# A change to a kernel

A Trainium2 kernel in Tile. Each change is traced through the code before it is run; then its result is given, and at the end why.

## The inputs

From the reference program:

~~~python
D_MODEL = 1024
BATCH = 1
SEQ = 2048
DEPTH = 1
DEC_BATCH = 1
DEC_SEQ = 32
PAST_LEN = 1024
CHUNK = 64
GDN_HEAD_DIM = 128
GDN_WIDTH = D_MODEL // 2
GDN_HEADS = GDN_WIDTH // GDN_HEAD_DIM
GDN_CONV = 4
QKV_COLS = 3 * GDN_WIDTH
S5_WIDTH = D_MODEL // 4
S5_GROUP = 16
S5_GROUPS = S5_WIDTH // S5_GROUP
S5_STATE = 64
CC_WIDTH = D_MODEL - GDN_WIDTH - S5_WIDTH
CC_KERNEL = 31
FFN_HIDDEN = -(-8 * D_MODEL // (3 * 256)) * 256
PLE_DIM = 256
OFF_Z = QKV_COLS
OFF_BA = OFF_Z + GDN_WIDTH
OFF_S5 = OFF_BA + 2 * GDN_HEADS
OFF_CC = OFF_S5 + S5_WIDTH
IN_COLS = OFF_CC + 2 * CC_WIDTH
kernel_name = 'hybrid_streaming_gdn_s5_conformer_step'
F32 = jnp.float32
_first_inputs = setup_inputs
_narrow_inputs = setup_inputs
~~~

The reference program's inputs, by name, type and shape:

~~~text
x_prompt: float32 [1, 2048, 1024]
x_sample: float32 [1, 32, 1024]
p_prompt: float32 [1, 1, 2048, 256]
p_sample: float32 [1, 1, 32, 256]
state_gdn: float32 [1, 1, 4, 128, 128]
state_gdn_conv: float32 [1, 1, 3, 1536]
state_s5: float32 [1, 1, 16, 64, 2]
state_conv: float32 [1, 1, 30, 256]
norm_mix: float32 [1, 1024]
w_in: float32 [1, 1024, 2824]
gdn_conv_w: float32 [1, 4, 1536]
gdn_a_log: float32 [1, 4]
gdn_dt_bias: float32 [1, 4]
gdn_norm: float32 [1, 128]
s5_lam_re: float32 [1, 16, 64]
s5_lam_im: float32 [1, 16, 64]
s5_log_dt: float32 [1, 16]
s5_b_re: float32 [1, 16, 64, 16]
s5_b_im: float32 [1, 16, 64, 16]
s5_c_re: float32 [1, 16, 16, 64]
s5_c_im: float32 [1, 16, 16, 64]
s5_d: float32 [1, 256]
s5_glu_w: float32 [1, 256, 256]
s5_glu_b: float32 [1, 256]
cc_dw_w: float32 [1, 31, 256]
cc_dw_b: float32 [1, 256]
cc_ln_g: float32 [1, 256]
cc_ln_b: float32 [1, 256]
w_out: float32 [1, 1024, 1024]
norm_ffn: float32 [1, 1024]
ffn_w1: float32 [1, 1024, 2816]
ffn_w3: float32 [1, 1024, 2816]
ffn_w2: float32 [1, 2816, 1024]
pe_w: float32 [1, 256, 1024]
pe_gate_w: float32 [1, 1024, 1024]
norm_final: float32 [1024]
~~~

## The kernel

This version passes the check below. Parts that the changes do not touch are left out, as marked.

~~~python
import math
from contextlib import ExitStack, contextmanager
import concourse.bass as bass
import concourse.tile as tile
from concourse import mybir
from concourse._compat import with_exitstack
F32 = mybir.dt.float32
F32R = mybir.dt.float32r
AF = mybir.ActivationFunctionType
ALU = mybir.AluOpType
AX = mybir.AxisListType
PSUM = bass.MemoryType.PSUM
DRAM = bass.MemoryType.DRAM
P = 128
TS = 32
BLK = 512
KD = 8
HID = 22
NH = 4
SB = 32
RR = 4
L5 = 8
TAPS = 31
NG = 4
HX = 8
WB = 3
STAGE = {"A": 7168, 0: 9216}
TWO_PI = 2.0 * math.pi
MAGIC = 12582912.0
def chunks_of(n):
    c = -(-n // 512)
    w = n // c
    return [(i * w, w) for i in range(c)]
def pieces(c0, cn, hist):
    out = []
    a, b = c0, min(c0 + cn, BLK)
    if a < b:
        out.append((0, hist + a, b - a))
    a, b = max(c0, BLK), c0 + cn
    if a < b:
        out.append((a - c0, hist + BLK + hist + (a - BLK), b - a))
    return out
class Ctx:
    pass
def rsqrt_cols(G, pool, v, shape, tag):
# ... lines 46 to 50 left out
    y = pool.tile([P, fl], F32, tag=tag + "y", name="rsy")[:n]
    t = pool.tile([P, fl], F32, tag=tag + "t", name="rst")[:n]
    o = pool.tile([P, fl], F32, tag=tag + "o", name="rso")[:n]
# ... lines 54 to 58 left out
def split_scaled(G, hi, lo, src, g):
    nc = G.nc
    nc.scalar.activation(hi, src, AF.Copy, scale=g)
    nc.vector.scalar_tensor_tensor(lo, src, g, hi.bitcast(F32), op0=ALU.mult, op1=ALU.subtract)
def load_weight(G, src, K, name, key):
    nc = G.nc
    shp = [P] + (list(K) if isinstance(K, tuple) else [K]) + [P]
    with G.first():
        wr = G.wraw.tile(shp, F32, tag="wr", name=f"wr_{name}")
        nc.sync.dma_start(wr, src)
        wh = G.whi.tile(shp, F32R, tag="wh", name=f"wh_{name}")
        wl = G.wlo.tile(shp, F32R, tag="wl", name=f"wl_{name}")
        kept = G.low.get((name, key))
        if kept is not None:
            nc.sync.dma_start(wl.bitcast(F32), kept)
        nc.scalar.activation(wh, wr, AF.Copy)
        if kept is None:
            e = nc.vector if name == "w3" else nc.gpsimd
            e.tensor_tensor(wl, wr, wh.bitcast(F32), op=ALU.subtract)
            if G.NB > 1:
                kept = G.dd.tile(shp, F32, tag=f"lo_{name}{key}", name=f"lo_{name}{key}")
                G.low[(name, key)] = kept
                nc.sync.dma_start(kept, wl.bitcast(F32))
    return wh, wl
def dense(G, pool, tag, w, xh, xl, ks, c0, cn, start=True, stop=True, ps=None):
    nc = G.nc
    wh, wl = w
    if ps is None:
        ps = pool.tile([P, 512], F32, tag=tag, name="ps_d")
    K = len(ks)
    G.step(3 * K * cn)
    with G.later():
        _dense(nc, ps, wh, wl, xh, xl, ks, K, c0, cn, start, stop)
    return ps
def _dense(nc, ps, wh, wl, xh, xl, ks, K, c0, cn, start, stop):
    for p_, (a, x) in enumerate(((wh, xh), (wl, xh), (wh, xl))):
        for i, k in enumerate(ks):
            nc.tensor.matmul(ps[:, :cn], a[:, i, :], x(k)[:, c0:c0 + cn],
                             start=start and p_ == 0 and i == 0, stop=stop and p_ == 2 and i == K - 1)
def bcast_cols(G, pool, tag, cols, n, dst):
    nc = G.nc
    nw = n // P
    for w0 in range(0, nw, 4):
        m = min(4, nw - w0)
        ps = pool.tile([P, 512], F32, tag=tag, name="ps_bc")
# ... lines 104 to 106 left out
    if n % P:
        ps = pool.tile([P, 512], F32, tag=tag, name="ps_bc")
        nc.tensor.transpose(ps[:, :P], cols[:, nw:nw + 1].to_broadcast([P, P]), G.ident)
        nc.scalar.activation(dst[:, nw * P:n], ps[:, P - n % P:P], AF.Copy)
def rms_bcast(G, pool, pspool, tag, ssum, n, dst, rest=False):
# ... lines 112 to 114 left out
    ps = pspool.tile([P, 512], F32, tag=tag, name="ps_ss")
# ... lines 116 to 119 left out
    v = pool.tile([P, 16], F32, tag="rms_v", name="rms_v")
    nc.vector.tensor_scalar(v[:, :nw], ps[:, :nw], 1.0 / (KD * P), 1e-6, op0=ALU.mult, op1=ALU.add)
    if tl and rest:
        nc.tensor.matmul(ps[:tl, 32:33], ssum[:, n - tl:n], G.ones[:, :1], start=True, stop=True)
        vt = pool.tile([P, 1], F32, tag="rms_vt", name="rms_vt")
# ... lines 125 to 130 left out
def cmul(nc, tmp, ore, oim, are, aim, bre, bim, eng=None):
    e = eng or nc.vector
    t0, t1, t2, t3 = tmp
    e.tensor_tensor(t0, are, bre, op=ALU.mult)
    e.tensor_tensor(t1, aim, bim, op=ALU.mult)
    e.tensor_tensor(t2, are, bim, op=ALU.mult)
    e.tensor_tensor(t3, aim, bre, op=ALU.mult)
    e.tensor_tensor(ore, t0, t1, op=ALU.subtract)
    e.tensor_tensor(oim, t2, t3, op=ALU.add)
def exp_cols(G, pool, out, x, n, w, tag, em1=None):
    V = G.nc.vector
    def t(nm, dt=F32):
        return pool.tile([P, w], dt, tag=tag + nm, name="ex" + nm)[:n]
# ... lines 144 to 165 left out
def s5_init(G, A, tp, pspool):
    nc = G.nc
    V = nc.vector
    C = Ctx()
    cp = tp
    def t8(name, w=8):
        return tp.tile([P, w], F32, tag=name, name=name)
    def ld(ap, shape, name, pool=tp):
        t = pool.tile(shape, F32, tag=name, name=name)
        nc.sync.dma_start(t, ap)
        return t
# ... lines 177 to 194 left out
    E = ee[:, :8]
# ... lines 196 to 210 left out
    def horner(coef, name):
        p = t8(name)
        V.tensor_scalar(p, y2, coef[-1], None, op0=ALU.mult)
        for c in reversed(coef[:-1]):
            V.scalar_tensor_tensor(p, p, c, y2, op0=ALU.add, op1=ALU.mult)
        return p
# ... lines 217 to 227 left out
    Lre = tp.tile([P, 9, 8], F32, tag="Lre", name="Lre")
    Lim = tp.tile([P, 9, 8], F32, tag="Lim", name="Lim")
# ... lines 230 to 233 left out
    q = [tp.tile([P, 32], F32, tag=f"q{i}", name=f"q{i}") for i in range(4)]
# ... lines 235 to 260 left out
    big = [tp.tile([P, 8, 144], F32, tag=f"big{i}", name=f"big{i}") for i in range(4)]
    sh = [P, 8, 16]
    Bre = tp.tile(sh, F32, tag="Bre", name="Bre")
    Bim = tp.tile(sh, F32, tag="Bim", name="Bim")
# ... lines 265 to 267 left out
    C.Hre = cp.tile([P, 8, 9, 16], F32, tag="Hre", name="Hre")
    C.nHim = cp.tile([P, 8, 9, 16], F32, tag="nHim", name="nHim")
    Pre = tp.tile([P, 8, 8, 16], F32, tag="Pre", name="Pre")
    Pim = tp.tile([P, 8, 8, 16], F32, tag="Pim", name="Pim")
# ... lines 272 to 282 left out
    for nm, src in (("PTre", Pre), ("PTim", Pim)):
        d = cp.tile([P, 8, P], F32, tag=nm, name=nm)
        for j0 in (0, 4):
            pt = pspool.tile([P, 512], F32, tag="pc", name="ps_pt")
# ... lines 287 to 290 left out
    kg = tp.tile([16, 16, 8, 16], F32, tag="kg", name="kg")
    kgv = kg.rearrange("p (j h) l c -> p j h l c", h=2)
    for j0 in (0, 4):
        for h in range(2):
            hs = slice(h * 64, h * 64 + 64)
            pt = pspool.tile([P, 512], F32, tag="pc", name="ps_kg")
# ... lines 297 to 301 left out
    dd = tp.tile([16, 16, 16], F32, tag="dd", name="dd")
    V.tensor_tensor(dd, G.ident[:16, None, :16].to_broadcast([16, 16, 16]), d16[:, :, None].to_broadcast([16, 16, 16]), op=ALU.mult)
    V.tensor_tensor(kg[:, :, 0], kg[:, :, 0], dd, op=ALU.add)
    C.Toep = cp.tile([P, 16, P], F32, tag="Toep", name="Toep")
# ... lines 306 to 309 left out
    NC = G.UB * BLK // L5
    W = NC + TS // L5
    C.fre = cp.tile([P, 8, W], F32, tag="fre", name="fre")
    C.fim = cp.tile([P, 8, W], F32, tag="fim", name="fim")
# ... lines 314 to 320 left out
    m = 1
    while m < NC:
        s3 = [P, 8, m]
        tmp = [x.rearrange("p a b -> p (a b)")[:, :8 * m].rearrange("p (a b) -> p a b", a=8) for x in big]
# ... lines 325 to 338 left out
    C.rho = G.cp.tile([P, 8], F32, tag="rho_c", name="rho_c")
    V.tensor_copy(C.rho, rho)
    C.rt = {}
    for w in (NC, W):
        t = cp.tile([P, 8, w], F32, tag=f"big{2 + (w == W)}", name=f"rt{w}")
# ... lines 344 to 348 left out
    for nm, src in (("PTre", C.PT[0]), ("PTim", C.PT[1]), ("Toep", C.Toep), ("fre", C.fre), ("fim", C.fim), (f"rt{NC}", C.rt[NC]), (f"rt{W}", C.rt[W])):
        d = G.dd.tile(list(src.shape), F32, tag="s5" + nm, name="s5" + nm)
        G.s5c[nm] = d
        nc.sync.dma_start(d, src)
    d = G.dd.tile([P, 8, 2, P], F32, tag="s5G", name="s5G")
# ... lines 354 to 357 left out
    G.rho = C.rho
def s5_unit(G, A, u, wp, pspool):
    nc = G.nc
    V = nc.vector
    last = u == G.NU - 1
    NC = G.UB * BLK // L5
    NCT = NC + (TS // L5 if last else 0)
# ... lines 365 to 367 left out
    S1 = None if last else G.kp.tile([P, 8, 2], F32, tag="s5x", name="s5x")
    fin = [wp.tile([P, 8, 2], F32, tag=f"fin{i}", name=f"fin{i}") for i in range(2)] if last else None
    gq = wp.tile([P, 2, n], F32, tag="gq", name="gq")
    glu_w = wp.tile([P, 2, 256], F32, tag="glu", name="glu")
    nc.sync.dma_start(glu_w, A.glu_w)
    for jq in range(4):
        js = slice(jq * 2, jq * 2 + 2)
        def ld(nm, shape, src, tag=None):
            t = wp.tile(shape, F32, tag="c_" + (tag or nm), name="c_" + nm)
            nc.sync.dma_start(t, src)
            return t
        ug = wp.tile([P, 4, NCT], F32, tag="ug", name="ug")
        for l in range(L5):
            nc.sync.dma_start(ug[l * 16:(l + 1) * 16], us[7 - l][jq * 64:(jq + 1) * 64].rearrange("(g ch) c -> ch g c", ch=16))
        PT = wp.tile([P, 2, 2, P], F32, tag="c_G", name="c_PT")
# ... lines 383 to 388 left out
        yield 3
        w = [wp.tile([P, 2, NCT], F32, tag=f"w{i}", name=f"w{i}") for i in range(2)]
        tm = [wp.tile([P, 2, NCT], F32, tag=f"tm{i}", name=f"tm{i}") for i in range(4)]
        for j0 in (0,):
            pv = []
            for ri in range(2):
                p_ = pspool.tile([P, 512], F32, tag="pc", name="ps_v")
                for j in range(j0, j0 + 2):
                    for h in range(2):
                        nc.tensor.matmul(p_[h * 64:(h + 1) * 64, (j - j0) * NCT:(j - j0 + 1) * NCT],
                                         PT[:, ri, j, h * 64:(h + 1) * 64], ug[:, 2 * j + h, :], start=True, stop=True)
                pv.append(p_[:, :2 * NCT].rearrange("p (j c) -> p j c", j=2))
            s = slice(j0, j0 + 2)
# ... lines 402 to 408 left out
        X = [wp.tile([P, 2, NC + 1], F32, tag=f"X{h}", name=f"X{h}") for h in range(2)]
        XD = [wp.tile([P, 2, TS // L5 + 1], F32, tag=f"XD{h}", name=f"XD{h}") for h in range(2)] if last else None
        half = [slice(0, 64), slice(64, 128)]
        sc = []
        for i in range(2):
            starts = [(X, 0, X0)] + ([(XD, NC, G.st5)] if last else [])
            for XX, c, x0 in starts:
# ... lines 416 to 421 left out
                c4 = wp.tile([P, 2], F32, tag="c4", name="c4")
# ... lines 423 to 441 left out
        yield 4
        ys = wp.tile([P, 4, NCT], F32, tag="ys", name="ys")
        ysv = ys.rearrange("p (j h) c -> p j h c", h=2)
        for j0 in (0,):
            for h in range(2):
                p_ = pspool.tile([P, 512], F32, tag="pc", name="ps_y")
                for j in range(j0, j0 + 2):
                    g = 2 * j + h
                    o = p_[:, (j - j0) * NCT:(j - j0 + 1) * NCT]
                    for cs, XX in [(slice(0, NC), X)] + ([(slice(NC, NCT), XD)] if last else []):
                        nc.tensor.matmul(o[:, cs], Toep[:, g], ug[:, g, cs], start=True, stop=False)
                        nc.tensor.matmul(o[:, cs], Gm[:, j, h], XX[h][:, j, 0:cs.stop - cs.start], start=False, stop=True)
                nc.scalar.activation(ysv[:, j0:j0 + 2, h], p_[:, :2 * NCT].rearrange("p (j c) -> p j c", j=2), AF.Copy)
        if jq % 2 == 0:
            yd = G.dp.tile([L5, P, NCT], F32, tag="yd", name="yd")
# ... lines 457 to 459 left out
        if jq % 2 == 0:
            continue
        jh = jq // 2
        yf = wp.tile([P, n], F32, tag="yf", name="yf")
        nc.sync.dma_start(yf.rearrange("p (s c) -> p s c", s=L5), yd.rearrange("s p c -> p s c"))
        t = wp.tile([P, n], F32, tag="gu", name="gu")
# ... lines 466 to 469 left out
        nc.scalar.activation(yf, yf, AF.Copy, scale=0.25)
        V.scalar_tensor_tensor(gq[:, jh], t, 1.0, yf, op0=ALU.add, op1=ALU.mult)
        yield 1 if jh == 0 else 5
    spc = 512 // NCT
    for j in range(2):
        yb = wp.tile([P, n], F32, tag="yf", name="yb")
        for s0 in range(0, L5, spc):
            s1 = min(s0 + spc, L5)
            c0, cn = s0 * NCT, (s1 - s0) * NCT
            p_ = pspool.tile([P, 512], F32, tag="pc", name="ps_glu")
            for k in range(2):
                nc.tensor.matmul(p_[:, :cn], glu_w[:, k, j * P:(j + 1) * P], gq[:, k, c0:c0 + cn], start=k == 0, stop=k == 1)
            t = wp.tile([P, n], F32, tag="gu", name="gu2")
# ... lines 483 to 486 left out
            yield 1
        for i in range(G.UB):
            b = u * G.UB + i
            nc.sync.dma_start(G.mixT[b][:, 4 + j], yb[:, i * BLK:i * BLK + G.ns[b]])
    if last:
        nc.sync.dma_start(A.s5_p, fin[0])
        nc.sync.dma_start(A.s5_s, fin[1])
    G.s5x = S1
class PhaseA:
    def __init__(self, G, A, ctx):
        self.G, self.A = G, A
        nc = G.nc
        V = nc.vector
        E = lambda name, bufs=1, **k: ctx.enter_context(G.tc.tile_pool(name=name, bufs=bufs, side="left", reuse_waits="tile", **k))
        self.wp = E("aw", 2)
        self.xp = E("ax", 12)
        cp = E("ac")
        def const(nm, shp, src):
            t = cp.tile(shp, F32, tag=nm, name=nm)
            nc.sync.dma_start(t, src)
            return t
        self.gm = const("gmix", [P, KD], A.norm_mix)
        self.cw = G.cw
        wr = G.wraw.tile([P, KD, 8], F32, tag="wr", name="wr_ba")
        nc.sync.dma_start(wr, A.w_ba)
        self.wba = cp.tile([P, KD, 16], F32R, tag="wba", name="wba")
        nc.scalar.activation(self.wba[:, :, 0:8], wr, AF.Copy)
        nc.gpsimd.tensor_tensor(self.wba[:, :, 8:16], wr, self.wba[:, :, 0:8].bitcast(F32), op=ALU.subtract)
        self.tails = cp.tile([P, 12, 3], F32, tag="tails", name="tails")
        nc.gpsimd.memset(self.tails, 0.0)
        self.taild = const("taild", [P, 12, 3], A.st_gconv)
    def conv(self, m, jj, b, hf, hl, bc, n, last, t0):
        G, A, wp = self.G, self.A, self.wp
        nc = G.nc
        V = nc.vector
        tails, taild, cw = self.tails, self.taild, self.cw
        w = load_weight(G, A.w_in[m], KD, "qkv", m)
        W = BLK + (3 + TS if last else 0)
        raw = wp.tile([P, W + 3], F32, tag="raw", name="raw")
# ... lines 526 to 538 left out
        acc = wp.tile([P, W], F32, tag="gacc", name="gacc")
# ... lines 540 to 542 left out
        th = wp.tile([P, W], F32, tag="gth", name="gth", bufs=1)
# ... lines 544 to 548 left out
    def block(self, b):
        G, A, wp = self.G, self.A, self.wp
        nc = G.nc
        V = nc.vector
        last = b == G.NB - 1
        t0 = b * BLK
        n = BLK + (TS if last else 0)
        ks = list(range(KD))
        hh, hl = [], []
        ssum = wp.tile([P, n], F32, tag="ssum", name="ssum", bufs=1)
        for k in ks:
            xk = wp.tile([P, n], F32, tag="xk" if b else ("xk", "raw", "gacc")[k % 3], name="xk")
            nc.sync.dma_start(xk, A.xT[:, k, t0:t0 + n])
            a = self.xp.tile([P, n], F32R, tag="ah", name="hh")
            c = self.xp.tile([P, n], F32R, tag="al", name="hl")
# ... lines 564 to 568 left out
            else:
                sq = wp.tile([P, n], F32, tag="sq", name="sq", bufs=1)
                nc.scalar.activation(sq, xk, AF.Square)
                (V if b == 0 else nc.gpsimd).tensor_tensor(ssum, ssum, sq, op=ALU.add)
        bc = wp.tile([P, n], F32, tag="bc", name="bc", bufs=1)
        rc, rt = rms_bcast(G, wp, G.psN, "pn", ssum, n, None, rest=True)
        hf = lambda k: hh[k]
        hl_ = lambda k: hl[k]
        fb = wp.tile([16, n], F32, tag="gacc", name="fb")
        for c0, cn in chunks_of(n):
            p_ = G.psD.tile([P, 512], F32, tag="pd", name="ps_d")
            with G.later():
                for k in ks:
                    nc.tensor.matmul(p_[:16, :cn], self.wba[:, k], hh[k][:, c0:c0 + cn], start=k == 0, stop=False)
# ... lines 583 to 586 left out
        for j in range(2):
            w = load_weight(G, A.w_in[16 + j], KD, "u5", j)
            ur = wp.tile([P, n], F32, tag="raw", name="u5r")
            for c0, cn in chunks_of(n):
# ... lines 591 to 593 left out
        with G.later():
            bcast_cols(G, G.psN, "pn", rc, n, bc)
            pb = G.psN.tile([P, 512], F32, tag="pn", name="ps_ba")
# ... lines 597 to 601 left out
            ba = wp.tile([P, 4, 8], F32, tag="ba", name="ba")
            bl = wp.tile([P, 5, 8], F32, tag="bl", name="bl")
# ... lines 604 to 606 left out
            if last:
                bad = wp.tile([TS, 1, 8], F32, tag="bad", name="bad", bufs=1)
# ... lines 609 to 616 left out
        for j, ur in enumerate(urs):
            u = wp.tile([P, L5, n // L5], F32, tag="gacc", name="u5")
            V.tensor_tensor(u, ur.rearrange("p (c s) -> p s c", s=L5), bc.rearrange("p (c s) -> p s c", s=L5), op=ALU.mult)
            co = (b % G.UB) * BLK // L5
            nc.sync.dma_start(G.us[b // G.UB][:, j * P:(j + 1) * P, co:co + n // L5].rearrange("s p c -> p s c"), u)
        for j in range(2):
            wg = load_weight(G, A.w_in[20 + j], KD, "ccg", j)
            wa = load_weight(G, A.w_in[18 + j], KD, "cca", j)
            xc = wp.tile([P, n], F32, tag="raw", name="xc")
            for c0, cn in chunks_of(n):
                cs = slice(c0, c0 + cn)
                pg = dense(G, G.psD, "pd", wg, hf, hl_, ks, c0, cn)
                th = wp.tile([P, n], F32, tag="gacc", name="cgth")[:, cs]
# ... lines 630 to 634 left out
            nc.sync.dma_start(G.xcd[b][:, j, 30:30 + n], xc)
            if not last:
                nc.sync.dma_start(G.xcd[b + 1][:, j, 0:30], xc[:, BLK - 30:BLK])
        for h in range(NH):
            self.conv(4 + h, 2 * h, b, hf, hl_, bc, n, last, t0)
            self.conv(h, 2 * h + 1, b, hf, hl_, bc, n, last, t0)
        for h in range(NH):
            self.conv(8 + h, 8 + h, b, hf, hl_, bc, n, last, t0)
        with G.later():
            for g in gs:
                for _ in g:
                    pass
        for h in range(NH):
            w = load_weight(G, A.w_in[12 + h], KD, "z", h)
            zz = wp.tile([P, n], F32, tag="gacc", name="zz")
# ... lines 650 to 653 left out
            th = wp.tile([P, n], F32, tag="gth", name="zth", bufs=1)
# ... lines 655 to 660 left out
def gates(G, A, wp, pspool, ba, w0, shp, tag, T):
    nc = G.nc
    V = nc.vector
    nt, nw = shp[0], shp[1]
    sh = [nt, nw, 4]
    N = nw * 4
    def tl(name):
        return wp.tile([P, nw, 4], F32, tag=tag + name, name=name)[:nt]
    f = lambda t, r=nt: t[:r, w0:w0 + nw].rearrange("p w h -> p (w h)")
    bt = tl("g_b")
    nc.scalar.activation(bt, ba[:, :, 0:4], AF.Tanh, scale=0.5)
# ... lines 672 to 676 left out
    V.tensor_scalar(ex, ex, -1.0, -80.0, op0=ALU.mult, op1=ALU.max)
    fx = lambda t: t.rearrange("p w h -> p (w h)")
    exp_cols(G, wp, fx(ex), fx(ex), nt, N, tag + "e")
    z = tl("g_z")
# ... lines 681 to 696 left out
    ps = pspool.tile([P, 512], F32, tag="pn", name="ps_gc")
    nc.tensor.matmul(ps[:nt, 0:N], G.triu[:nt, :nt], g2, start=True, stop=True)
    nc.tensor.matmul(ps[:, 128:128 + N], G.ones[:nt, :], g2, start=True, stop=True)
    V.tensor_copy(f(T.gc), ps[:nt, 0:N])
    V.tensor_scalar(f(T.ngc), ps[:nt, 0:N], -1.0, None, op0=ALU.mult)
# ... lines 702 to 706 left out
def conformer_block(G, A, b, wp, pspool):
    nc = G.nc
    V = nc.vector
# ... lines 710 to 712 left out
    W = BLK + (30 + TS if last else 0)
    xc = wp.tile([P, 2, W + 30], F32, tag="xc", name="xc")
# ... lines 715 to 724 left out
    acc = wp.tile([P, 2, W], F32, tag="cacc", name="cacc")
# ... lines 726 to 733 left out
    tk = wp.tile([P, 5, 256], F32, tag="ctk", name="ctk")
    mv = wp.tile([P, 5, 2], F32, tag="cmv", name="cmv")
    for w, o in enumerate(offs):
        p_ = pspool.tile([P, 512], F32, tag="pc", name="ps_ct")
# ... lines 738 to 740 left out
        st = wp.tile([P, 6], F32, tag="cst", name="cst")
# ... lines 742 to 745 left out
    ve = wp.tile([P, 5], F32, tag="cve", name="cve")
    V.tensor_scalar(ve[:, :nw], mv[:, :nw, 1], 1e-5, None, op0=ALU.add)
    rs = rsqrt_cols(G, wp, ve[:, :nw], [P, nw], "cln")
    nm = wp.tile([P, 5], F32, tag="cnm", name="cnm")
    V.scalar_tensor_tensor(nm[:, :nw], mv[:, :nw, 0], -1.0, rs, op0=ALU.mult, op1=ALU.mult)
    yield 2
    pj = [pspool.tile([P, 512], F32, tag="pc", name=f"ps_cf{j}") for j in range(2)]
    pd = pspool.tile([P, 512], F32, tag="pc", name="ps_cfd") if last else None
# ... lines 754 to 758 left out
    for j in range(2):
        xn = wp.tile([P, n], F32, tag="cxn", name="cxn")
# ... lines 761 to 763 left out
        th = wp.tile([P, n], F32, tag="cth", name="cth")
# ... lines 765 to 767 left out
def gdn_group(G, A, sp, pspool, T, tw, nt, nw, S, b, c_out):
    nc = G.nc
    V = nc.vector
# ... lines 771 to 773 left out
    kq = sp.tile([P, 8, nn], F32, tag="kq", name="kq", bufs=1)
    vf = sp.tile([P, NH, nn], F32, tag="vf", name="vf", bufs=1)
    if b in G.raw:
        c0 = c_out + (3 if c_out >= BLK else 0)
        raws = [sp.tile([P, 4, nn + 3], F32, tag=tg, name="raw" + tg, bufs=1) for tg in ("AQ", "X", "XT")]
# ... lines 779 to 781 left out
        for i, dst in enumerate((kq[:, 0:4], kq[:, 4:8], vf)):
# ... lines 783 to 788 left out
            th = sp.tile([P, 4, nn], F32, tag="U", name="cth", bufs=1)
# ... lines 790 to 796 left out
    pn_ = pspool.tile([P, 512], F32, tag="pm", name="ps_nrm")
    ss3 = pn_[:nt, :nw * NH].rearrange("p (w h) -> p w h", w=nw)
    sq = sp.tile([P, NH, nn], F32, tag="U", name="qsq", bufs=1)
# ... lines 800 to 803 left out
    se = sp.tile([P, 2, nw, NH], F32, tag="se", name="se", bufs=1)[:nt]
    V.tensor_scalar(se[:, 1], ss3, 1e-6, None, op0=ALU.add)
    br2 = sp.tile([P, nw, NH], F32, tag="br", name="br2")[:nt]
    U = sp.tile([P, nh, nt], F32, tag="U", name="U", bufs=1)[:nt]
    AQ = sp.tile([P, nh, nt], F32, tag="AQ", name="AQ", bufs=1)[:nt]
    X = sp.tile([P, nh, nt], F32, tag="X", name="X", bufs=1)[:nt]
    XT = sp.tile([P, nh, nt], F32, tag="XT", name="XT", bufs=1)[:nt]
    nc.gpsimd.memset(X, 0.0)
    for w in range(nw):
        cw = slice(w * nt, (w + 1) * nt)
        gb = pspool.tile([P, 512], F32, tag="pm", name="ps_gb")
# ... lines 815 to 817 left out
        Dt = sp.tile([P, NH, nt], F32, tag="t1", name="Dt")[:nt]
# ... lines 819 to 821 left out
        eg = sp.tile([P, NH, nt], F32, tag="rk", name="eg", bufs=1)
        nc.scalar.activation(eg, gb3, AF.Exp)
        Ds = sp.tile([P, NH, nt], F32, tag="t2", name="Ds")[:nt]
        nc.gpsimd.tensor_tensor(Ds, Dt, G.strict[:nt, None, :nt].to_broadcast([nt, NH, nt]), op=ALU.mult)
        yield 2
        for h0 in (0, 2):
            kk = pspool.tile([P, 512], F32, tag="pm", name="ps_kk")
# ... lines 829 to 832 left out
            dg = sp.tile([P, NH, P], F32, tag="t1", name="dg")[:nt, :2, :nt]
# ... lines 834 to 845 left out
    ri = sp.tile([P, nw, NH], F32, tag="ri", name="ri")[:nt]
    V.tensor_tensor(ri, se[:, 0], rs[:, 0], op=ALU.mult)
    rq = sp.tile([P, nw, NH], F32, tag="rq", name="rq")[:nt]
    V.tensor_scalar(rq, rs[:, 1], P ** -0.5, None, op0=ALU.mult)
    vt = sp.tile([P, nw, NH, P], F32, tag="vt", name="vt", bufs=1)[:nt]
    for w in range(nw):
        pv = pspool.tile([P, 512], F32, tag="pm", name="ps_vt")
# ... lines 853 to 856 left out
    ud = G.dp.tile([nr, nh, SB, SB], F32, tag="ud", name="ud")
# ... lines 858 to 861 left out
    NP = RR * np_
    cu = sp.tile([P, SB, SB], F32, tag="vf", name="cu", bufs=1)[:NP]
    cx = sp.tile([P, SB // RR, SB], F32, tag="zy", name="cx", bufs=1)[:NP]
# ... lines 865 to 869 left out
    ct = sp.tile([P, NH, P], F32, tag="t1", name="ct").rearrange("p h c -> p (h c)")
# ... lines 871 to 878 left out
    d = G.dp.tile([nr, nh, SB // RR, RR, SB], F32, tag="xd", name="xd")
# ... lines 880 to 887 left out
    while hb < nt:
# ... lines 889 to 892 left out
        def half(t, i):
            return t.rearrange("p (o x c) -> p o x c", x=2, c=hb)[:, :, i]
        def heads3(t, rows):
            return t[:, :NH * nhf].rearrange("p (h c) -> p h c", h=NH)[rows]
        qs, zs = [], []
        for w in range(nw):
            pq = pspool.tile([P, 512], F32, tag="pm", name="ps_q")
            for h in range(NH):
                nc.tensor.matmul(heads3(pq, bb)[:, h], U[a, w * NH + h, bb], half(XT[a, w * NH + h], 0), start=True, stop=True)
            q = sp.tile([P, NH, nt], F32, tag="t1", name="Q")
# ... lines 903 to 910 left out
        for w in range(nw):
            pz = pspool.tile([P, 512], F32, tag="pm", name="ps_z")
# ... lines 913 to 924 left out
        if 2 * hb < nt:
            m = slice(0, 64) if hb == 32 else slice(0, nt)
            mn = m.stop
            for w in range(nw):
                px = pspool.tile([P, 512], F32, tag="pm", name="ps_x")
# ... lines 930 to 935 left out
    o_ = sp.tile([P, nw, NH, P], F32, tag="vf", name="o", bufs=1)[:nt]
    for w in range(nw):
        cw = slice(w * nt, (w + 1) * nt)
        pk = pspool.tile([P, 512], F32, tag="pm", name="ps_ks")
# ... lines 940 to 942 left out
        rk = sp.tile([P, 2, NH, P], F32, tag="rk", name="rk", bufs=1)[:nt]
        R, kd = rk[:, 0], rk[:, 1]
        for h in range(NH):
            V.scalar_tensor_tensor(R[:, h], pk3[:, h], T.negegc[:nt, tw + w, h:h + 1], vt[:, w, h], op0=ALU.mult, op1=ALU.add)
        kt = pspool.tile([P, 512], F32, tag="pm", name="ps_kt")
# ... lines 948 to 951 left out
        py = pspool.tile([P, 512], F32, tag="pm", name="ps_vn")
# ... lines 953 to 955 left out
        vn = sp.tile([P, NH, P], F32, tag="t2", name="vn")[:nt]
        V.tensor_tensor(vn, py3, br2[:nt, w, :, None].to_broadcast([nt, NH, P]), op=ALU.mult)
        yield 1
        pn = pspool.tile([P, 512], F32, tag="pm", name="ps_s")
# ... lines 960 to 962 left out
        S2 = G.kp.tile([P, NH, P], F32, tag="S", name="S")
        for h in range(NH):
            V.scalar_tensor_tensor(S2[:, h], S[:, h], T.egl[:, tw + w, h:h + 1], pn3[:, h], op0=ALU.mult, op1=ALU.add)
        po = pspool.tile([P, 512], F32, tag="pm", name="ps_o")
# ... lines 967 to 971 left out
        S = S2
        yield 1
    sq = sp.tile([P, nw, NH, P], F32, tag="U", name="osq", bufs=1)[:nt]
    nc.scalar.activation(sq, o_, AF.Square)
    ms = sp.tile([P, nw, NH], F32, tag="oms", name="oms")[:nt]
    V.tensor_reduce(ms, sq, axis=AX.X, op=ALU.add)
    r2 = sp.tile([P, nw, NH], F32, tag="or2", name="or2")[:nt]
# ... lines 979 to 983 left out
    for w in range(nw):
        V.tensor_tensor(o_[:, w], o_[:, w], r2[:, w, :, None].to_broadcast([nt, NH, P]), op=ALU.mult)
        yield 1
        zy = sp.tile([P, 2, NH, nt], F32, tag="zy", name="zy", bufs=1)
        zt, ya = zy[:, 0], zy[:, 1]
        nc.sync.dma_start(zt, G.zgd[b][:, :, c_out + w * nt:c_out + (w + 1) * nt])
        pt = pspool.tile([P, 512], F32, tag="pm", name="ps_ot")
# ... lines 991 to 996 left out
class PhaseF:
    def __init__(self, G, A, ctx):
        self.G, self.A = G, A
        nc = G.nc
        E = lambda name, bufs=1, **k: ctx.enter_context(G.tc.tile_pool(name=name, bufs=bufs, side="left", reuse_waits="tile", **k))
        cp = E("fc")
        self.ap = E("fa", NG + 3)
        self.wp = E("fw", 2)
        self.bp = E("fb", KD)
        self.hp = E("fh", KD + HX)
        self.g2 = cp.tile([P, KD], F32, tag="g2", name="g2")
        nc.sync.dma_start(self.g2, A.norm_ffn)
        self.g3 = cp.tile([P, KD], F32, tag="g3", name="g3")
        nc.sync.dma_start(self.g3, A.norm_final)
    def split(self, dh, dl, src, odd):
        nc = self.G.nc
        nc.scalar.activation(dh, src, AF.Copy)
        e = nc.gpsimd if odd else nc.vector
        e.tensor_tensor(dl, src, dh.bitcast(F32), op=ALU.subtract)
    def block(self, b):
        G, A, wp, bp, ap_ = self.G, self.A, self.wp, self.bp, self.ap
        nc = G.nc
        V = nc.vector
# ... lines 1020 to 1023 left out
        def acts():
            return [bp.tile([P, n], F32R, tag="ah", name="fah") for _ in ks], [bp.tile([P, n], F32R, tag="al", name="fal") for _ in ks]
        hb = []
        ah, al = acts()
        for k in range(KD):
            h = self.hp.tile([P, n], F32, tag="hb", name="hb")
# ... lines 1030 to 1033 left out
        ssum = wp.tile([P, n], F32, tag="ssum", name="ssum2", bufs=1)
        def squares(m):
            if m == 0:
                nc.scalar.activation(ssum, hb[m], AF.Square)
            else:
                sq = wp.tile([P, n], F32, tag="t0", name="sq2")
                nc.scalar.activation(sq, hb[m], AF.Square)
                V.tensor_tensor(ssum, ssum, sq, op=ALU.add)
# ... lines 1042 to 1047 left out
        bc = wp.tile([P, n], F32, tag="bc", name="bc2", bufs=1)
# ... lines 1049 to 1053 left out
        def hidden(j):
            w1 = load_weight(G, A.w1[j], KD, "w1", j)
            w3 = load_weight(G, A.w3[j], KD, "w3", j)
            fa = ap_.tile([P, n], F32R, tag="acth", name="acth")
            fb = ap_.tile([P, n], F32R, tag="actl", name="actl")
            act[j] = (fa, fb)
            for c0, cn in ch:
                cs = slice(c0, c0 + cn)
                p1 = dense(G, G.psD, "pd", w1, lambda k: fh[k], lambda k: fl[k], ks, c0, cn)
                if j == 0 and c0 == 0:
                    with G.later():
                        bcast_cols(G, G.psN, "pn", rc, n, bc)
                a = wp.tile([P, 512], F32, tag="t0", name="fa")[:, :cn]
                V.tensor_tensor(a, p1[:, :cn], bc[:, cs], op=ALU.mult)
                th = wp.tile([P, 512], F32, tag="t1", name="fth")[:, :cn]
                nc.scalar.activation(th, a, AF.Tanh, scale=0.5)
                V.scalar_tensor_tensor(a, th, 1.0, a, op0=ALU.add, op1=ALU.mult)
                p3 = dense(G, G.psD, "pd", w3, lambda k: fh[k], lambda k: fl[k], ks, c0, cn)
                V.scalar_tensor_tensor(th, p3[:, :cn], 0.5, bc[:, cs], op0=ALU.mult, op1=ALU.mult)
                V.tensor_tensor(a, a, th, op=ALU.mult)
                nc.scalar.activation(fa[:, cs], a, AF.Copy)
                V.tensor_tensor(fb[:, cs], a, fa[:, cs].bitcast(F32), op=ALU.subtract)
        for g0 in range(0, HID, NG):
            gr = list(range(g0, min(g0 + NG, HID)))
            for j in gr + [gr[-1] + 1, gr[-1] + 2]:
                if j < HID and j not in act:
                    hidden(j)
            for m in range(KD):
# ... lines 1082 to 1084 left out
                for c0, cn in ch:
                    p_ = dense(G, G.psD, "pd", w, lambda k: act[k][0], lambda k: act[k][1], gr, c0, cn)
                    V.tensor_tensor(hb[m][:, c0:c0 + cn], hb[m][:, c0:c0 + cn], p_[:, :cn], op=ALU.add)
        ah, al = acts()
# ... lines 1089 to 1091 left out
        for k in range(2):
            mx = wp.tile([P, n], F32, tag="t1", name="px")
            nc.sync.dma_start(mx, A.pT[:, k, t0:t0 + n])
            x = ap_.tile([P, n], F32R, tag="acth", name="peh")
            y = ap_.tile([P, n], F32R, tag="actl", name="pel")
            self.split(x, y, mx, k % 2)
            ph.append((x, y))
        ssum = wp.tile([P, n], F32, tag="ssum", name="ssum3", bufs=1)
        for m in range(KD):
# ... lines 1101 to 1104 left out
            for c0, cn in ch:
                cs = slice(c0, c0 + cn)
                pe = dense(G, G.psD, "pd", wpe, lambda k: ph[k][0], lambda k: ph[k][1], [0, 1], c0, cn)
                pg = dense(G, G.psD, "pd", wg, lambda k: ah[k], lambda k: al[k], ks, c0, cn)
                th = wp.tile([P, 512], F32, tag="t1", name="gth2")[:, :cn]
                nc.scalar.activation(th, pg[:, :cn], AF.Tanh, scale=0.5)
# ... lines 1111 to 1115 left out
        bc = wp.tile([P, n], F32, tag="bc", name="bc3", bufs=1)
# ... lines 1117 to 1124 left out
def trunk_kernel(ctx: ExitStack, tc: tile.TileContext, A):
    nc = tc.nc
    G = Ctx()
    G.tc, G.nc = tc, nc
    PB = 1000000
    G.pr = {"first": 2 * PB, "heads": 3 * PB, "later": 4 * PB}
    @contextmanager
    def at(which):
        old = getattr(G, "cur", None)
        if old is not None:
            G.pr[old] = tc.cur_priority
        G.cur = which
        tc.cur_priority = G.pr[which]
        yield
        G.pr[which] = tc.cur_priority
        G.cur = old
        if old is not None:
            tc.cur_priority = G.pr[old]
    G.chains = []
    G.acc = 0
    def advance(c):
        if c[1] > 1:
            c[1] -= 1
            return True
        with at("later"):
            c[1] = next(c[0], 0)
        return c[1] > 0
    def step(cols):
        G.acc += cols
        while G.acc >= G.stage:
            G.acc -= G.stage
            G.chains = [c for c in G.chains if advance(c)]
    def flush(done=lambda: False):
        while G.chains and not done():
            G.chains = [c for c in G.chains if advance(c)]
    G.step, G.flush = step, flush
    G.stage = STAGE["A"]
    G.start = lambda g: G.chains.append([g, 0])
    G.first = lambda: at("first")
    G.heads = lambda: at("heads")
    G.later = lambda: at("later")
    ctx.enter_context(at("first"))
    G.T = A.xT.shape[2]
    G.NB = (G.T - TS) // BLK
    NB = G.NB
    E = lambda name, bufs=1, **k: ctx.enter_context(tc.tile_pool(name=name, bufs=bufs, **k))
    G.ns = [BLK + (TS if b == NB - 1 else 0) for b in range(NB)]
    G.dp = E("dram", 2, space=DRAM)
    G.dd = dd = E("dram1", 1, space=DRAM)
    G.mixT = [dd.tile([P, KD, n], F32, tag=f"mixT{b}", name=f"mixT{b}") for b, n in enumerate(G.ns)]
    G.raw = set(range(2, NB))
    wid = lambda b: G.ns[b] + (3 + 3 * (b == NB - 1) if b in G.raw else 0)
    G.sild = [dd.tile([P, 12, wid(b)], F32, tag=f"sild{b}", name=f"sild{b}") for b in range(NB)]
    G.zgd = [dd.tile([P, NH, n], F32, tag=f"zgd{b}", name=f"zgd{b}") for b, n in enumerate(G.ns)]
    G.xcd = [dd.tile([P, 2, 30 + n], F32, tag=f"xcd{b}", name=f"xcd{b}") for b, n in enumerate(G.ns)]
    G.UB = 2 if NB % 2 == 0 else 1
    G.NU = NB // G.UB
    G.us = [dd.tile([L5, 256, sum(G.ns[u * G.UB:(u + 1) * G.UB]) // L5], F32, tag=f"us{u}", name=f"us{u}") for u in range(G.NU)]
    G.low = {}
    G.s5c = {}
    G.s5x = None
    G.cp = cp = E("const")
    G.kp = E("keep", 2)
    G.wraw = E("wraw", WB)
    G.whi = E("whi", WB)
    G.wlo = E("wlo", WB)
    G.psD = E("psd", 3, space=PSUM)
    G.psN = E("psn", 1, space=PSUM)
    G.psM = E("psm", 2, space=PSUM)
    def const(nm, shp, src, half=False):
        t = cp.tile(shp, F32, tag=nm, name=nm)
        nc.sync.dma_start(t, src)
        if half:
            nc.vector.tensor_scalar(t, t, 0.5, None, op0=ALU.mult)
        return t
    with G.heads():
        G.ident = const("ident", [P, P], A.c_ident)
        G.ones = const("ones", [P, P], A.c_ones)
        G.triu = const("triu", [P, P], A.c_triu)
        G.mneg = const("mneg", [P, P], A.c_mneg)
        G.strict = const("strict", [P, P], A.c_strict)
        G.cw = const("cw", [P, 12, 4], A.conv_w, half=True)
        G.mhalf = cp.tile([P, 1], F32, tag="mhalf", name="mhalf")
        nc.gpsimd.memset(G.mhalf, -0.5)
        G.dtb = const("dtb", [P, NH], A.dt_bias)
        G.nea = const("nea", [P, NH], A.a_log)
        exp_cols(G, cp, G.nea, G.nea, P, NH, "nea")
        nc.vector.tensor_scalar(G.nea, G.nea, -1.0, None, op0=ALU.mult)
        G.gnw = const("gnw", [P, 1], A.gdn_norm, half=True)
        G.glu_b = const("glu_b", [P, 2], A.glu_b, half=True)
        G.st5 = const("st5", [P, 8, 2], A.st_s5)
        G.ccw = Ctx()
        for nm, shp, src in (("w", [P, 2, TAPS], A.cc_w), ("b", [P, 2], A.cc_b), ("g", [P, 2], A.ln_g), ("bb", [P, 2], A.ln_b)):
            setattr(G.ccw, nm, const("cc_" + nm, shp, src, half=nm in ("g", "bb")))
        for nm, n, nt in (("tp_", NB * 4, P), ("td_", 1, TS)):
            T = Ctx()
            for f in ("beta", "gc", "ngc", "negegc", "ekd", "egl"):
                setattr(T, f, cp.tile([P if f == "egl" else nt, n, NH], F32, tag=nm + f, name=nm + f))
            setattr(G, nm, T)
    S = G.kp.tile([P, NH, P], F32, tag="S", name="S0")
    nc.gpsimd.memset(S, 0.0)
    R = lambda name, bufs=1: tc.tile_pool(name=name, bufs=bufs, side="right", reuse_waits="tile")
    def conf(b, wp):
        return conformer_block(G, A, b, wp, G.psM)
    def gdn_part(b, i, S, sp):
        S = yield from gdn_group(G, A, sp, G.psM, G.tp_, b * 4 + 2 * i, P, 2, S, b, 256 * i)
        if b == NB - 1 and i == 1:
            nc.sync.dma_start(A.gdn_p, S)
            Sd = G.kp.tile([P, NH, P], F32, tag="S", name="Sd0")
            nc.sync.dma_start(Sd, A.st_gdn)
            Sd = yield from gdn_group(G, A, sp, G.psM, G.td_, 0, TS, 1, Sd, b, BLK)
            nc.sync.dma_start(A.gdn_s, Sd)
        return S
    state = [S]
    def conf_of(b):
        with R(f"cc_{b}") as wp:
            yield from conf(b, wp)
    def s5_of(u):
        with R(f"s5_{u}") as wp:
            yield from s5_unit(G, A, u, wp, G.psM)
    def gdn_of(b):
        with R(f"gd_{b}", 2) as sp:
            for i in range(2):
                state[0] = yield from gdn_part(b, i, state[0], sp)
    def run(*gens):
        for g in gens:
            yield from g
    with ExitStack() as cx:
        pa = PhaseA(G, A, cx)
        pa.block(0)
        box = {}
        def first_s5():
            while "w5" not in box:
                yield 1
            yield from s5_unit(G, A, 0, box["w5"], G.psM)
            box["done"] = True
        def first_heads():
            with R("s5i") as tp:
                yield from s5_init(G, A, tp, G.psM)
            with R("s5_0") as w5:
                box["w5"] = w5
                yield from conf_of(0)
                yield from gdn_of(0)
                while "done" not in box:
                    yield 1
        G.start(first_heads())
        for b in range(1, NB):
            if b == G.UB:
                G.start(first_s5())
            pa.block(b)
        if NB == G.UB:
            G.start(first_s5())
        G.flush()
    pf = PhaseF(G, A, ctx)
    ready = [0]
    def later_heads():
        for b in range(1, NB):
            yield from conf_of(b)
            if b % G.UB == 0:
                yield from s5_of(b // G.UB)
            yield from gdn_of(b)
            ready[0] = b
    G.start(later_heads())
    for b in range(NB):
        G.flush(lambda: ready[0] >= b)
        G.stage = STAGE.get(b, STAGE["A"])
        pf.block(b)
def _layout(np, d):
    f = lambda a: np.ascontiguousarray(np.asarray(a), dtype=np.float32)
    def feat(v, k):
        return np.asarray(v).reshape(k, P).T
    def wt(w):
        K, M = w.shape
        return np.asarray(w).reshape(K // P, P, M // P, P).transpose(2, 1, 0, 3)
    def tok(x):
        return np.asarray(x).T.reshape(-1, P, x.shape[0]).transpose(1, 0, 2)
    def pair(a):
        a = np.asarray(a)
        return np.moveaxis(a.reshape((8, P) + a.shape[2:]), 0, 1)
    def row(v):
        return np.repeat(np.asarray(v)[None, :], P, 0)
    w_in = np.asarray(d["w_in"][0])
    ba0 = 2048
    cols = np.concatenate([w_in[:, :ba0], w_in[:, ba0 + 8:]], axis=1)
    o = {}
    o["xT"] = tok(np.concatenate([d["x_prompt"][0], d["x_sample"][0]], 0))
    o["pT"] = tok(np.concatenate([d["p_prompt"][0, 0], d["p_sample"][0, 0]], 0))
    o["w_in"] = wt(cols)
    o["w_ba"] = w_in[:, ba0:ba0 + 8].reshape(KD, P, 8).transpose(1, 0, 2)
    o["w_out"] = wt(d["w_out"][0])
    o["w1"] = wt(d["ffn_w1"][0])
    o["w3"] = wt(d["ffn_w3"][0])
    o["w2"] = wt(d["ffn_w2"][0])
    o["pe_w"] = wt(d["pe_w"][0])
    o["pe_gate"] = wt(d["pe_gate_w"][0])
    for a, b in (("norm_mix", d["norm_mix"][0]), ("norm_ffn", d["norm_ffn"][0]), ("norm_final", d["norm_final"])):
        o[a] = feat(b, KD)
    o["conv_w"] = np.asarray(d["gdn_conv_w"][0]).T.reshape(12, P, 4).transpose(1, 0, 2)
    o["a_log"] = row(d["gdn_a_log"][0])
    o["dt_bias"] = row(d["gdn_dt_bias"][0])
    o["gdn_norm"] = np.asarray(d["gdn_norm"][0])[:, None]
    o["st_gdn"] = np.asarray(d["state_gdn"][0, 0]).transpose(1, 0, 2)
    o["st_gconv"] = np.asarray(d["state_gdn_conv"][0, 0]).T.reshape(12, P, 3).transpose(1, 0, 2)
    o["st_conv"] = np.asarray(d["state_conv"][0, 0]).T.reshape(2, P, 30).transpose(1, 0, 2)
    o["st_s5"] = pair(d["state_s5"][0, 0])
    o["lam_re"] = pair(d["s5_lam_re"][0])
    o["lam_im"] = pair(d["s5_lam_im"][0])
    o["log_dt"] = pair(np.repeat(np.asarray(d["s5_log_dt"][0])[:, None], 64, 1))
    o["b_re"] = pair(d["s5_b_re"][0])
    o["b_im"] = pair(d["s5_b_im"][0])
    o["c_re"] = pair(np.asarray(d["s5_c_re"][0]).transpose(0, 2, 1))
    o["c_im"] = pair(np.asarray(d["s5_c_im"][0]).transpose(0, 2, 1))
    o["s5_d"] = np.asarray(d["s5_d"][0]).reshape(16, 16).T
    o["glu_w"] = np.asarray(d["s5_glu_w"][0]).reshape(2, P, 256).transpose(1, 0, 2)
    o["glu_b"] = feat(d["s5_glu_b"][0], 2)
    o["cc_w"] = np.asarray(d["cc_dw_w"][0]).T.reshape(2, P, TAPS).transpose(1, 0, 2)
    o["cc_b"] = feat(d["cc_dw_b"][0], 2)
    o["ln_g"] = feat(d["cc_ln_g"][0], 2)
    o["ln_b"] = feat(d["cc_ln_b"][0], 2)
    i = np.arange(P)
    o["c_ident"] = np.eye(P)
    o["c_rows"] = np.repeat(np.eye(SB).reshape(SB // RR, RR, SB).transpose(1, 0, 2)[:, None], 4 * 2 * NH, 1)
    o["c_ones"] = np.ones((P, P))
    o["c_triu"] = (i[:, None] <= i[None, :])
    o["c_strict"] = (i[:, None] < i[None, :])
    o["c_mneg"] = np.where(i[:, None] <= i[None, :], 0.0, -1e30)
    return {k: f(v) for k, v in o.items()}
def _out_shapes(T):
    return {"yT": (P, KD, T), "gdn_p": (P, NH, P), "gconv_p": (P, 12, 3), "s5_p": (P, 8, 2), "conv_p": (P, 2, 30),
            "gdn_s": (P, NH, P), "gconv_s": (P, 12, 3), "s5_s": (P, 8, 2), "conv_s": (P, 2, 30)}
def _unlayout(np, r, TP):
    y = r["yT"].transpose(2, 1, 0).reshape(-1, KD * P)
    def gdn(a):
        return a.transpose(1, 0, 2)[None, None]
    def ch(a):
        return a.transpose(2, 1, 0).reshape(1, 1, a.shape[2], -1)
    def s5(a):
        return a.transpose(1, 0, 2).reshape(1, 1, 16, 64, 2)
    out = (y[None, :TP], y[None, TP:], gdn(r["gdn_p"]), ch(r["gconv_p"]), s5(r["s5_p"]), ch(r["conv_p"]),
           gdn(r["gdn_s"]), ch(r["gconv_s"]), s5(r["s5_s"]), ch(r["conv_s"]))
    return tuple(np.ascontiguousarray(a) for a in out)
def kernel(**inputs):
    import numpy as _np
    import concourse.bacc as _bacc
    import concourse.tile as _tile
    from concourse import mybir as _mybir
# ... lines 1371 to 1373 left out
    T = data["xT"].shape[2]
    A = Ctx()
    arrays = {}
    for name, a in data.items():
        arrays[f"in_{name}"] = a
        setattr(A, name, nc.dram_tensor(f"in_{name}", a.shape, _mybir.dt.from_np(a.dtype), kind="ExternalInput").ap())
    outs = _out_shapes(T)
    for name, shape in outs.items():
        setattr(A, name, nc.dram_tensor(f"out_{name}", shape, F32, kind="ExternalOutput").ap())
# ... lines 1383 to 1387 left out
~~~

## The check

Each version is built for the chip and then run in the instruction-level simulator with its race detector on. The run must end, and the outputs must be finite and agree with the reference within bounds. A version can fail by a data race, a semaphore race, a deadlock, NaN or inf, wrong values, a read of memory that it has not written, or a refusal by the build. The simulator fills memory that was never written with NaN and refuses most reads of bytes that still belong to an earlier tile. Tile gives a tile its slot at its first write; tiles of one tag take their slots in the order in which the code first writes them, while other ready work may be reordered; a deadlock over slots is found when the kernel is built. The race detector takes semaphore waits and drains, with what follows from them, as order. Queue order serves between TensorE's matmuls and transposes, except in the row-tile case below; on another engine it does not order a compute instruction's write after an earlier compute instruction's read, whatever the distance. It also counts as data races, when nothing orders them, two engines on one PSUM bank and 32-partition quadrant, reads included; two matmuls from different row tiles of one tiling mode into one bank and quadrant; and two Pool instructions in which different Q7 cores both read or both write the same 16 partitions, the cores being counted from each operand's start partition. A wait on an engine's compute instruction covers its earlier compute instructions. Most reads of SBUF or PSUM bytes last written under another tensor's name are refused, padding included.

## Change 1, to the kernel above

~~~diff
--- before.py
+++ after.py
@@ -386,7 +386,7 @@
         rt = ld("rt", [P, 2, NCT], G.s5c[f"rt{NCT}"][:, js])
         Gm = ld("G", [P, 2, 2, P], G.s5c["G"][:, js])
         Toep = ld("Toep", [P, 4, P], G.s5c["Toep"][:, jq * 4:jq * 4 + 4])
-        yield 3
+        yield 2
         w = [wp.tile([P, 2, NCT], F32, tag=f"w{i}", name=f"w{i}") for i in range(2)]
         tm = [wp.tile([P, 2, NCT], F32, tag=f"tm{i}", name=f"tm{i}") for i in range(4)]
         for j0 in (0,):
@@ -439,7 +439,7 @@
                     V.tensor_copy(fin[1][half[h], js, i], XD[h][half[i], :, TS // L5])
                 else:
                     V.tensor_copy(S1[half[h], js, i], X[h][half[i], :, NC])
-        yield 4
+        yield 3
         ys = wp.tile([P, 4, NCT], F32, tag="ys", name="ys")
         ysv = ys.rearrange("p (j h) c -> p j h c", h=2)
         for j0 in (0,):
@@ -469,7 +469,7 @@
         nc.scalar.activation(t, t, AF.Tanh, scale=math.sqrt(2.0 / math.pi))
         nc.scalar.activation(yf, yf, AF.Copy, scale=0.25)
         V.scalar_tensor_tensor(gq[:, jh], t, 1.0, yf, op0=ALU.add, op1=ALU.mult)
-        yield 1 if jh == 0 else 5
+        yield 1 if jh == 0 else 4
     spc = 512 // NCT
     for j in range(2):
         yb = wp.tile([P, n], F32, tag="yf", name="yb")
@@ -499,7 +499,7 @@
         V = nc.vector
         E = lambda name, bufs=1, **k: ctx.enter_context(G.tc.tile_pool(name=name, bufs=bufs, side="left", reuse_waits="tile", **k))
         self.wp = E("aw", 2)
-        self.xp = E("ax", 12)
+        self.xp = E("ax", 11)
         cp = E("ac")
         def const(nm, shp, src):
             t = cp.tile(shp, F32, tag=nm, name=nm)
@@ -619,6 +619,7 @@
             V.tensor_tensor(u, ur.rearrange("p (c s) -> p s c", s=L5), bc.rearrange("p (c s) -> p s c", s=L5), op=ALU.mult)
             co = (b % G.UB) * BLK // L5
             nc.sync.dma_start(G.us[b // G.UB][:, j * P:(j + 1) * P, co:co + n // L5].rearrange("s p c -> p s c"), u)
+        G.u5 = b + 1
         for j in range(2):
             wg = load_weight(G, A.w_in[20 + j], KD, "ccg", j)
             wa = load_weight(G, A.w_in[18 + j], KD, "cca", j)
@@ -1141,6 +1142,7 @@
         if old is not None:
             tc.cur_priority = G.pr[old]
     G.chains = []
+    G.u5 = 0
     G.acc = 0
     def advance(c):
         if c[1] > 1:
@@ -1239,9 +1241,6 @@
     def conf_of(b):
         with R(f"cc_{b}") as wp:
             yield from conf(b, wp)
-    def s5_of(u):
-        with R(f"s5_{u}") as wp:
-            yield from s5_unit(G, A, u, wp, G.psM)
     def gdn_of(b):
         with R(f"gd_{b}", 2) as sp:
             for i in range(2):
@@ -1249,44 +1248,45 @@
     def run(*gens):
         for g in gens:
             yield from g
+    box = {"ready": -1, "runs": 0}
+    def s5_chain():
+        while "w5" not in box:
+            yield 1
+        for u in range(G.NU):
+            while G.u5 < (u + 1) * G.UB:
+                yield 1
+            yield from s5_unit(G, A, u, box["w5"], G.psM)
+            box["runs"] = u + 1
+    def ready(b):
+        return box["ready"] >= b and box["runs"] * G.UB > b
+    def heads_chain():
+        with R("s5i") as tp:
+            yield from s5_init(G, A, tp, G.psM)
+        with R("s5_0") as w5:
+            box["w5"] = w5
+            yield from conf_of(0)
+            yield from gdn_of(0)
+            box["ready"] = 0
+            while box["runs"] < G.NU:
+                yield 1
+        for b in range(1, NB):
+            yield from conf_of(b)
+            yield from gdn_of(b)
+            box["ready"] = b
     with ExitStack() as cx:
         pa = PhaseA(G, A, cx)
         pa.block(0)
-        box = {}
-        def first_s5():
-            while "w5" not in box:
-                yield 1
-            yield from s5_unit(G, A, 0, box["w5"], G.psM)
-            box["done"] = True
-        def first_heads():
-            with R("s5i") as tp:
-                yield from s5_init(G, A, tp, G.psM)
-            with R("s5_0") as w5:
-                box["w5"] = w5
-                yield from conf_of(0)
-                yield from gdn_of(0)
-                while "done" not in box:
-                    yield 1
-        G.start(first_heads())
+        G.start(heads_chain())
         for b in range(1, NB):
-            if b == G.UB:
-                G.start(first_s5())
+            if b == min(G.UB, NB - 1):
+                G.start(s5_chain())
             pa.block(b)
-        if NB == G.UB:
-            G.start(first_s5())
-        G.flush()
+        if NB == 1:
+            G.start(s5_chain())
+        G.flush(lambda: ready(0))
     pf = PhaseF(G, A, ctx)
-    ready = [0]
-    def later_heads():
-        for b in range(1, NB):
-            yield from conf_of(b)
-            if b % G.UB == 0:
-                yield from s5_of(b // G.UB)
-            yield from gdn_of(b)
-            ready[0] = b
-    G.start(later_heads())
     for b in range(NB):
-        G.flush(lambda: ready[0] >= b)
+        G.flush(lambda: ready(b))
         G.stage = STAGE.get(b, STAGE["A"])
         pf.block(b)
 def _layout(np, d):
~~~

### Trace

1. Hunks in order.
 - `s5_unit`: `yield 3`→`2`, `yield 4`→`3`, `5`→`4`. Only pacing of emission changes.
 - `PhaseA.__init__`: pool `ax` goes from 12 to 11 slots for tags `ah` and `al`.
 - `block`: `G.u5 = b + 1` after the two writes into `G.us`.
 - `trunk_kernel`: `G.u5 = 0`. `s5_of` goes, and with it pool `s5_1`. Unit 1 now uses the tags of `s5_0`.
 - `s5_chain`, `heads_chain` and `ready` replace `first_s5`, `first_heads` and `later_heads`. The flush before `PhaseF` ends at `ready(0)` instead of emptying the chains.

2. Constants. T = 2048 + 32 = 2080, so `NB` = 2048/512 = 4, `UB` = 2, `NU` = 2, and `ns` = 512, 512, 512, 544. NC = 1024/8 = 128. NCT is 128 for unit 0 and 132 for unit 1.

3. Yields. `advance` counts `c[1]` down and calls `next` once it reaches 1 or less. No tile or operand depends on the value. Each yield stands between emitted pieces, and Tile derives waits from accesses, so a smaller number moves emission earlier only. What matters is whether producers are emitted before consumers, which steps 5 to 8 follow.

4. Do 11 slots hold a block's operands? A block allocates eight `hh` and eight `hl`, all live until the last z projection. 8 ≤ 11. Block 1's tiles 0 to 2 take the three spare slots. Tile 3 takes block 0's tile 0, which is released by that tile's last matmul in block 0. Those matmuls depend on weights, PSUM and block 0's data, on nothing of block 1. From block 1 on, `xk` has its own tag, used nowhere else, so an `xk` held up behind a full `ah` blocks only later `xk` tiles. In block 0 the `raw` and `gacc` slots are used first by `xk`, and all eleven `ah` slots are free then. There is no cycle; one tile less of prefetch.

5. Does unit 0 read a written `us[0]`? `if b == min(G.UB, NB - 1)` gives b = 2. `G.start(s5_chain())` comes after `pa.block(1)`, which left `G.u5` = 2. The test `while G.u5 < (u + 1) * G.UB` is 2 < 2, false, so unit 0 may go. Blocks 0 and 1 each wrote both j halves at `co` = 0 and 64: 128 columns. Complete.

6. Does unit 1 start too early? Its test is `G.u5 < 4`. Block 2 sets 3. Block 3 sets 4 only after the loop `for j, ur in enumerate(urs)`, whose DMA writes columns 64 to 131 (`n // L5` = 68). Steps happen inside `dense`, so `step` can resume the chain only in the following `ccg` projections or later. Both halves of `us[1]` have been emitted by then. The printed loop closes this.

7. State between units. `G.s5x = S1` is the last line of unit 0. `yield from s5_unit(...)` creates unit 1's generator after unit 0 has returned, so its body sees the tile. S1 is in `kp`, tag `s5x`, two slots, not in the closing pool. How X0 is formed is among the omitted lines; it is in the function body, which runs after the assignment in either version.

8. Can `heads_chain` overrun phase A? After `runs` = 2 it goes on to `conf_of(1)`, possibly inside `pa.block(3)`. Block 1's `xcd`, `sild` and `zgd` are emitted by then. Could it reach `conf_of(3)` or `gdn_of(3)`, whose `xcd[3]` and `zgd[3]` are completed by block 3 itself? No printed guard prevents that, so the steps are counted. After `G.u5 = 4`, block 3 makes 4 conformer, 12 conv and 4 z projections of 544 columns: 20 × 24 × 544 = 261120 columns (the conv and z calls are on omitted lines; one projection per loaded weight is taken). Divided by 7168, about 36 steps. Unit 1 takes four times 2 + 1 + 3 + 1 (the two ones are on left-out lines), plus 1 and 4, giving 33; its GLU has `spc` = 512//132 = 3, so 3 pieces times two, 6 more. That is 39 steps. None remain, and `conf_of(1)`, `gdn_of(1)` with its many yields, and the same for block 2 come first. `conf_of(3)` falls after block 3.

9. Do the FFN blocks see finished `mixT`? `ready(b)` needs `box["ready"] >= b and box["runs"] * G.UB > b`. For b = 0 that is conf and gdn of 0 plus unit 0. For b = 1, `heads_chain` has passed `runs` = 2 anyway. For b = 2, runs·2 = 4 > 2. For b = 3, 4 > 3. Unit 1 writes `G.mixT[b][:, 4 + j]` for 2 and 3 before `runs` becomes 2. `pf.block(b)` is emitted after its flush, so Tile records each read after the write.

10. Can a flush spin for ever? `heads_chain` waits on `runs`, `s5_chain` on `w5` and `u5`. `w5` is set after `s5_init` without needing the other chain, and `u5` is 4 after phase A. Both terminate.

11. Pool lifetime. `box["runs"] = u + 1` follows the unit, and only a later advance of `heads_chain` leaves `with R("s5_0")`. No tile of unit 1 is taken after the close. `cc_0` and `gd_0` open and close inside `s5_0`, so the right side is LIFO. `cx` closes left pools; a right pool may stay open across this, as the sides are separate. If `s5_0` is still open when `PhaseF` opens its pools, conf and gdn of 0 are finished, so the right side has `s5_0` alone.

12. Shared tags. Unit 1's shapes are larger under the same tag; slots are sized to the largest tile. Growth: `gq` 256 B, `yf` and `gu` 128 each, `ug` and `ys` 64 each, six `w`/`tm` 192, three coefficient tiles about 96, plus small `XD` and `fin`. That is some 1 KiB before padding; `ax` gives back 2 × 544 × 4 = 4352 B. In phase F the right-hand need is still the largest of cc, S5 and gd, the S5 pool now having unit 1's shapes as `s5_1` had. The full total cannot be formed.

13. PSUM. Unit 1 now interleaves with conf or gdn of block 0. `pc` has two slots; `pv` holds two with no yield between, and each is consumed in the same piece. conf of the last block, which takes three `pc` tiles, runs after unit 1, so nothing interleaves with it. Regions: 2 × 132 = 264 and 3 × 132 = 396 columns, within 512. Banks: 3 + 1 + 2·2 = 8, unchanged.

14. Single slots reused between units (`glu`, `gq`, `c_*`): unit 1's first write waits for unit 0's last reader, and unit 0 does not need unit 1. No cycle.

15. Weighing. No fault follows. The riskiest new access is unit 1's read of `us[1]` inside block 3, closed by `G.u5 = b + 1` standing after both writes; next the unguarded advance towards block 3's heads, closed by the count in step 8. The expectation is that the version passes, with residual doubt over space and slot order.

Verdict before the run: it passes the check (chance of passing: 85 in 100).

### Result

The version passed the check. It also gave the right result on a Trainium2 chip.

## Why change 1 passed

A near version was refused by the build:

~~~text
ValueError: Not enough space for pool "gd_0" with 48.9375 kb per partition, max_allocated=0 in MemoryType.SB. There was 48 kb per partition left
  Pool allocated at kernel.py:1245
  line 1384, in kernel: trunk_kernel(tc, A)
~~~

From that version to this one:

~~~diff
--- before.py
+++ after.py
@@ -500,5 +500,5 @@
         E = lambda name, bufs=1, **k: ctx.enter_context(G.tc.tile_pool(name=name, bufs=bufs, side="left", reuse_waits="tile", **k))
         self.wp = E("aw", 2)
-        self.xp = E("ax", 12)
+        self.xp = E("ax", 11)
         cp = E("ac")
         def const(nm, shp, src):
~~~

The place nearest to breaking is the SBUF total in phase A. `heads_chain` opens `conf_of(0)` and `gdn_of(0)` inside `with R("s5_0") as w5:`, so pool `gd_0` lies on the right while `s5_0` and the left pools of `PhaseA` are still held. Unit 1 now also runs in `box["w5"]`, where `s5_of` used to open a pool of its own. A tag is sized to its largest tile, so `s5_0` grows with NCT from 128 to 132 and gains `XD` and `fin`: by the printed shapes about 1.1 KiB unpadded (omitted coefficient loads assumed).

The near version keeps `E("ax", 12)`, and its build says `gd_0` needs 48.9375 KiB with 48 KiB left. The gap is 0.9375 KiB, 960 bytes. The growth is likely what uses it up, since the kernel before the change fitted with 12. `E("ax", 11)` drops one slot of `ah` and one of `al`, each up to 544 × 4 = 2176 bytes: 4352 bytes, more than 960. Eleven slots still hold one block's eight tiles.

The rule, that pools open together must fit, comes from the message.

The trace in hindsight. Step 12 decided it: the growth of about 1 KiB against 4352 bytes given back by `ax`. It did not name the tight moment, `gd_0` inside `s5_0` in phase A, though step 11 states that nesting; its own sentence on the right side speaks of phase F alone. The message gives the margin that step 12 could not form: 960 bytes short with 12 slots.

Recounted: 261120 / 7168 is 36.4, unit 1 takes 33 + 6 = 39 advances, and 3 + 1 + 4 banks make 8. Step 8 rests on left-out conv and z calls, step 7 on the left-out reading of `S1`. The pass settles the doubts over space and slot order.

To carry over. When a pool that stays open around others takes over work with larger tiles, add its growth to every pool nested in it and to the pools open on the other side, at the moment all are held, and compare with what the same change frees.
